# Two-layer conditioned transformer with differential attention, convolution branch and gated FFN

A Trainium2 kernel in Tile, and a series of changes to it. Each change is traced through the code, then its result is given.

Each operand of `gemm` is split into a rounded F32R high part and a remainder, and `gemm` accumulates their products in PSUM tiles of tag `mm`. `Stream` loads weights by DMA into `wraw` tiles, copies the high part on ScalarE and subtracts on VectorE. Python generators interleave independent parts of the work: `weave` mixes projections, transposes and the convolution branch, and `boundary` overlaps the end of one block with the norm and first projections of the next. SBUF tiles of the `slots` pool have one slot per tag, reused by successive owners. Tile derives the semaphores and the slot waits from the order in which the code writes and reads the tiles.

## The inputs

The reference program's inputs, by name, type and shape:

~~~text
x: float32 [1, 512, 1024]
c: float32 [1, 1024]
ctx: float32 [1, 256, 1024]
c_ctx: float32 [1024]
ada_w: float32 [2, 1024, 6144]
ada_b: float32 [2, 6144]
norm1_g: float32 [2, 1024]
norm2_g: float32 [2, 1024]
w_in: float32 [2, 1024, 8704]
sgu_ln_g: float32 [2, 512]
sgu_w: float32 [2, 4, 128, 128]
sgu_b: float32 [2, 4, 128]
q_norm_g: float32 [2, 64]
k_norm_g: float32 [2, 64]
lam_q1: float32 [2, 64]
lam_k1: float32 [2, 64]
lam_q2: float32 [2, 64]
lam_k2: float32 [2, 64]
subln_g: float32 [2, 128]
conv_w: float32 [2, 3, 512]
w_br_a: float32 [2, 512, 1024]
w_br_b: float32 [2, 1024, 1024]
w_br_c: float32 [2, 512, 1024]
w_out: float32 [2, 1024, 1024]
ffn_up: float32 [2, 1024, 5632]
ffn_conv_w: float32 [2, 3, 5632]
ffn_conv_b: float32 [2, 5632]
ffn_down: float32 [2, 2816, 1024]
~~~

## The kernel

This version passes the check below. Parts that the changes do not touch are left out, as marked.

~~~python
import math
from contextlib import ExitStack
from itertools import islice
import numpy as np
import concourse.bass as bass
import concourse.tile as tile
from concourse import mybir
from concourse.masks import make_identity
F32 = mybir.dt.float32
F32R = mybir.dt.float32r
I32 = mybir.dt.int32
AF = mybir.ActivationFunctionType
ALU = mybir.AluOpType
AX = mybir.AxisListType
PSUM = bass.MemoryType.PSUM
DRAM = bass.MemoryType.DRAM
NL, NC, T, D = 512, 256, 768, 1024
NH, QD, VD = 8, 64, 128
FF = 2816
NFT = FF // 128
EPS = 1e-6
GROUPS = [(0, 8), (8, 16), (16, 22)]
C_U, C_VS, C_Q, C_K, C_V, C_C, C_G = 0, 512, 1024, 2048, 3072, 4096, 5632
PC_ADAB, PC_N1, PC_N2, PC_CW, PC_FW, PC_FB, PC_SUB, PC_LNG = 0, 48, 56, 64, 76, 208, 252, 253
PC_N = 257
RW_QG, RW_KG, RW_QS, RW_KS, RW_LAM, RW_N = 0, 64, 128, 192, 256, 512
N_HALF = 2 * (NH * 3 + 12 + 4 + 4 + 24 + 8 + 8 + 8 + 44 + 24)
N_ADA = 4 * 24
N_LAST = 3
N_VS = 2
def weave(*gens, tick=lambda: None):
    act = [[g, 0.0, float(tot)] for g, tot in gens]
    while act:
# ... lines 34 to 40 left out
class Stream:
    def __init__(self, nc, dram, pool, rbufs, sbufs):
        self.nc, self.dram, self.pool = nc, dram, pool
        self.rbufs, self.sbufs = rbufs, sbufs
        self.lo_eng, self.late = nc.vector, False
        self.keys, self.loaded, self.split, self.done, self.want = [], 0, 0, 0, 0
        self.raw, self.hl, self.pend = {}, {}, []
    def load_to(self, n):
        self.want = max(self.want, min(n, N_HALF))
        while self.loaded < min(self.want, self.done + self.rbufs):
            i = self.loaded
            t = self.pool.tile([128, 1024], F32, tag="wraw", bufs=self.rbufs, name="wraw")
            self.nc.sync.dma_start(t, self.dram[i])
            self.raw[i] = t
            self.loaded += 1
    def low(self, upto=N_HALF):
        while self.pend and self.pend[0][0] <= upto:
            i, raw, hi, lo = self.pend.pop(0)
            self.lo_eng.tensor_tensor(lo, raw, hi.bitcast(F32), ALU.subtract)
            self.done += 1
        self.load_to(0)
    def split_to(self, n):
        n = min(n, N_HALF)
        while self.split < n:
            i = self.split
            self.load_to(i + 1)
            if i not in self.raw:
                self.low()
            raw = self.raw.pop(i)
            hi = self.pool.tile([128, 1024], F32R, tag="whi", bufs=self.sbufs, name="whi")
            lo = self.pool.tile([128, 1024], F32R, tag="wlo", bufs=self.sbufs, name="wlo")
            self.nc.scalar.copy(hi, raw)
            self.pend.append((i, raw, hi, lo))
            self.hl[i] = (hi, lo)
            self.split += 1
            if not self.late:
                self.low()
    def take(self, *key, ahead=1):
        i = len(self.keys)
        self.keys.append(key)
        self.split_to(i + 1 + ahead)
        self.low(i)
        self.load_to(i + 1 + ahead + self.rbufs)
        return self.hl.pop(i)
    def ahead(self):
        i = len(self.keys) + 2
        self.split_to(i)
        self.load_to(i + self.rbufs)
class Raw:
    def __init__(self, nc, dram, pool, bufs):
        self.nc, self.dram, self.pool, self.bufs, self.limit = nc, dram, pool, bufs, 0
        self.keys, self.loaded, self.raw = [], 0, {}
    def load_to(self, n):
        while self.loaded < min(n, self.limit):
            i = self.loaded
            t = self.pool.tile([128, 1024], F32, tag="araw", bufs=self.bufs, name="araw")
            self.eng.dma_start(t, self.dram[i])
            self.raw[i] = t
            self.loaded += 1
    def start(self, pool, chunks, bufs, eng):
        self.eng = eng
        self.pool, self.bufs = pool, bufs
        self.limit = len(self.keys) + 4 * chunks
        self.load_to(len(self.keys) + min(bufs, 2))
    def take(self, *key):
        i = len(self.keys)
        self.keys.append(key)
        self.load_to(i + 1)
        return self.raw.pop(i)
class Net:
    def __init__(self, tc, d, out):
        self.tc, self.nc, self.d, self.out = tc, tc.nc, d, out
        self.later, self.pre, self.cp, self.defer = [], {}, {}, None
        self.bg = iter(())
        self.np = 0
        self.sq_eng = self.nc.vector
    def rsqrt(self, pool, v, n, tag):
        y = pool.tile([128, n], F32, tag=tag + "y", bufs=1, name="rsy")
        t = pool.tile([128, n], F32, tag=tag + "t", bufs=1, name="rst")
        nv = pool.tile([128, n], F32, tag=tag + "n", bufs=1, name="rsn")
        self.rsqrt_in(y, v, t, nv)
        return y
    def rsqrt_in(self, y, v, t, nv):
        for _ in self.rsqrt_ops(y, v, t, nv):
            pass
    def rsqrt_ops(self, y, v, t, nv):
        nc = self.nc
# ... lines 128 to 139 left out
    def tick(self, n):
        for _ in islice(self.bg, n):
            pass
    def split(self, hi, lo, x):
        self.nc.scalar.copy(hi, x)
        self.nc.vector.tensor_tensor(lo, x, hi.bitcast(F32), ALU.subtract)
    def gemm(self, w, ks, xs, segs, pss, c0=0, first=True, last=True):
        nc = self.nc
        hi, lo = w
        n = len(ks)
        for i, k in enumerate(ks):
            hh = hi[:, (c0 + k) * 128:(c0 + k + 1) * 128]
            hl = lo[:, (c0 + k) * 128:(c0 + k + 1) * 128]
            xh, xl = xs[k]
            st, sp = first and i == 0, last and i == n - 1
            for (o, m, _), ps in zip(segs, pss):
                nc.tensor.matmul(ps[:, :m], lhsT=hh, rhs=xh[:, o:o + m], start=st, stop=False)
# ... lines 157 to 159 left out
    def fm(self, key, ks=None, xs=None, segs=None, w=None, c0=0, ahead=True):
        segs = segs or self.segs
        w = w or self.ws.take(*key)
        pss = [self.mm.tile([128, 512], F32, tag="mm", name="mm") for _ in segs]
# ... lines 164 to 168 left out
    def flush(self):
        todo, self.later = self.later, []
        for f in todo:
            f()
    def ada_fin(self, cols, l, n):
        for s, c in enumerate(cols):
            self.nc.vector.tensor_tensor(self.mod[l][s][:, 4 * n:4 * n + 4], c,
                                         self.pc[l][:, PC_ADAB + 4 * n:PC_ADAB + 4 * n + 4], ALU.add)
    def ada_pe(self, l, n):
        nc = self.nc
        ps = self.ad.tile([128, 512], F32, tag="ad", name="ad")
        for q in range(8):
# ... lines 181 to 184 left out
            if q % 2:
                self.ast.load_to(len(self.ast.keys) + self.ast.bufs)
            if q < 7:
                yield 1000
        rows = self.small.tile([2, 512], F32, tag="adarow", bufs=1, name="adarow")
        nc.scalar.copy(rows, ps[0:2, :])
        yield 1000
        def fin():
            pt = self.ad.tile([128, 512], F32, tag="ad", name="ad")
            for i in range(4):
                nc.tensor.transpose(pt[:, 2 * i:2 * i + 2], rows[:, i * 128:(i + 1) * 128], self.ident[0:2, 0:2])
            pv = pt[:, 0:8].rearrange("p (i s) -> p s i", s=2)
            self.ada_fin([pv[:, s, :] for s in range(2)], l, n)
        yield fin
    def ada_dve(self, l, n):
        nc = self.nc
        ns = 2 if l == 0 or n < 4 else 1
        acc = [self.ast.pool.tile([128, 512], F32, tag=f"aacc{s}", bufs=2, name="aacc") for s in range(ns)]
# ... lines 203 to 215 left out
        def fin():
            pt = self.ad.tile([128, 512], F32, tag="ad", name="ad")
# ... lines 218 to 223 left out
    def ada_rows(self, pool):
        self.srow = pool.tile([128, 1024, 2], F32, tag="srow", bufs=1, name="srow")
        self.nc.gpsimd.dma_start(self.srow.rearrange("p k s -> p (k s)"), self.sscr[0:1, :].to_broadcast([128, 2048]))
        self.junk = lambda: pool.tile([128, 512], F32, tag="junk", bufs=1, name="junk")
    def ada_t(self, l, n):
        nc = self.nc
        ns = 2 if l == 0 or n < 4 else 1
        acc = self.small.tile([128, 3, 4], F32, tag="aacc", bufs=2, name="aacc")
# ... lines 232 to 259 left out
    def scales(self, l, which):
        ns = 2 if l == 0 or which == 0 else 1
        b0 = 24 * which
        return [(self.small.tile([128, 8], F32, tag=f"A{s}", bufs=2, name="acol"), self.mod[l][s][:, b0:b0 + 8])
                for s in range(ns)]
    def scales_set(self, sc, l, which, c0=0, c1=8):
        g = (PC_N1, PC_N2)[which]
        for s, (a, _) in enumerate(sc):
            self.nc.vector.scalar_tensor_tensor(a[:, c0:c1], self.mod[l][s][:, 24 * which + 8 + c0:24 * which + 8 + c1],
                                                1.0, self.pc[l][:, g + c0:g + c1], ALU.add, ALU.mult)
    def sq_acc(self, pool, k, x, o, m):
        nc = self.nc
        if k == 0:
            if o == 0:
                self.acc = pool.tile([128, T], F32, tag="nacc", bufs=1, name="nacc")
            nc.scalar.activation(self.acc[:, o:o + m], x, AF.Square)
        else:
            if self.defer is None:
                s = pool.tile([128, T], F32, tag="nsq", bufs=2, name="nsq")[:, :m]
            else:
                s = pool.tile([128, 256], F32, tag="nsb", bufs=2, name="nsb")[:, :m]
# ... lines 281 to 286 left out
    def norm_stat(self, o, m, bg=False):
        nc = self.nc
        nb = m // 128
        ps = self.ad.tile([128, 512], F32, tag="ad", name="st")
        for b in range(nb):
            nc.tensor.matmul(ps[:, b:b + 1], lhsT=self.acc[:, o + b * 128:o + (b + 1) * 128],
                             rhs=self.ones[:, 0:1], start=True, stop=True)
        v = self.small.tile([128, nb], F32, tag=f"nv{nb}", bufs=2, name="nv")
        nc.vector.tensor_scalar(v, ps[:, 0:nb], 1.0 / D, EPS, ALU.mult, ALU.add)
        if not bg:
            return self.rsqrt(self.small, v, nb, f"n{nb}")
        y, t, nv = (self.small.tile([128, nb], F32, tag=f"n{nb}{c}", bufs=1, name="rs") for c in "ytn")
        self.bg = self.rsqrt_ops(y, v, t, nv)
        return y
    def norm_rows(self, dst, r, m):
        nc = self.nc
        ps = self.ad.tile([128, 512], F32, tag="ad", name="st")
        for b in range(m // 128):
            nc.tensor.matmul(ps[:, b * 128:(b + 1) * 128], lhsT=r[:, b:b + 1].to_broadcast([128, 128]),
                             rhs=self.ident, start=True, stop=True)
        nc.scalar.copy(dst, ps[:, :m])
    def norm_h(self):
        self.h = []
        for k in range(8):
            hh = self.slots.tile([128, T], F32R, tag=f"H{2 * k}", name="hh")
            hl = self.slots.tile([128, T], F32R, tag=f"H{2 * k + 1}", name="hl")
            self.h.append((hh, hl))
    def norm_apply(self, tmp, sc, xs, rb, seg, cut=8, pre=False):
        nc = self.nc
        o, m, s = seg
        a, b = sc[s]
        def scaled(k):
            t = tmp()[:, :m]
            nc.vector.scalar_tensor_tensor(t, xs[k], a[:, k:k + 1], rb, ALU.mult, ALU.mult)
            return t
        t = scaled(0)
        if pre:
            yield
        for k in range(8):
            t = t or scaled(k)
            hh, hl = (q[:, o:o + m] for q in self.h[k])
            nc.scalar.activation(hh, t, AF.Identity, bias=b[:, k:k + 1])
            t1 = scaled(k + 1) if k + 1 not in (cut, 8) else None
            self.tick(2)
            nc.vector.scalar_tensor_tensor(hl, t, b[:, k:k + 1], hh.bitcast(F32), ALU.add, ALU.subtract)
            self.tick(1)
            t = t1
            yield
    def halves(self, pkeys, segs, evac):
        ws, pss = [], []
        def step(k, part, which=None):
            o = part[0]
            for i, key in enumerate(pkeys):
                if which not in (None, i):
                    continue
                if len(ws) == i:
                    ws.append(self.ws.take(*key, ahead=0))
                    pss.append({})
                j = min(len(segs) - 1, 1 if o else 0)
                if j not in pss[i]:
                    pss[i][j] = self.mm.tile([128, 512], F32, tag="mm", name="mm")
                ps = pss[i][j] if j else pss[i][0][:, o:]
                self.gemm(ws[i], [k], self.h, [part], [ps], first=(k == 0), last=(k == 7))
        def finish(part, k0):
            n = len(pkeys)
            for i, key in enumerate(pkeys):
                for k in range(k0 if type(k0) is int else k0[i], 8):
                    step(k, part, i)
                evac(key, [pss[i][j] for j in sorted(pss[i])])
                if i < n - 1:
                    self.ws.split_to(len(self.ws.keys) + i + 1)
                    self.ws.load_to(len(self.ws.keys) + i + 1 + self.ws.rbufs)
        return step, finish
    def startup(self, xp, xt, load_x, pkeys, evac):
# ... lines 361 to 368 left out
        rb = xp.tile([128, T], F32, tag="rb", bufs=1, name="rb")
        ada = self.ada_chunks(self.ada_pe, [(0, 2), (0, 0)])
        g3, g1 = (self.ada_chunks(f, [(0, n)]) for f, n in ((self.ada_dve, 3), (self.ada_pe, 1)))
        def two(*gs):
            for g in gs:
                next(g)
                next(g)
# ... lines 376 to 398 left out
        tmp = lambda: xp.tile([128, T], F32, tag="nsq", bufs=2, name="nt")
# ... lines 400 to 406 left out
        for k in range(4):
# ... lines 408 to 411 left out
            if k:
                step(k - 1, pa, 1)
            if k == 1:
                self.ws.split_to(3)
        step(3, pa, 1)
        two(g3)
        two(g1)
        for k in range(4):
            next(gb)
            for i in range(3):
                step(k, pb, i)
            if k:
                two(g3)
                if k == 3:
                    for _ in g3:
                        pass
                two(g1)
        step(0, pa, 2)
        step(1, pa, 2)
        for _ in g1:
            pass
        step(2, pa, 2)
        step(3, pa, 2)
        self.scales_set(sc, 0, 0, 4, 8)
        next(ga)
        for k in range(4, 8):
            step(k, pa, 0)
            step(k, pa, 1)
            next(ga if k < 7 else gb)
        for k in range(4, 8):
            if k < 7:
                next(gb)
            step(k, pa, 2)
        self.ws.low()
        self.ws.late = False
        finish(pb, 4)
    def parts(self):
        return [(0, 512, 0), (512, 256, 1)] if len(self.segs) == 2 else [(0, 256, 0), (256, 256, 0)]
    def boundary(self, pool, l, which, xt, pkeys, segs, evac, tail, xb=None, tmpb=None):
        parts = self.parts()
        (ao, am, _), (bo, bm, _) = parts
        sc = self.scales(l, which)
        self.scales_set(sc, l, which)
        both = xb is None
        tmp = lambda: pool.tile([128, T], F32, tag="nsq", bufs=2, name="nt")
        rb = pool.tile([128, T], F32, tag="rb", bufs=1, name="rb")
        rbb = rb[:, bo:bo + bm] if both else xb[8]
        xa = [x[:, ao:ao + am] for x in xt]
        todo = []
        tkeys, ks, xs, resid = tail
        self.ws.late = True
        ws = [self.ws.take(*key, ahead=0 if i else len(tkeys) - 1) for i, key in enumerate(tkeys)]
        m0 = 8 - len(tkeys)
        for i, w in enumerate(ws):
            ps = self.mm.tile([128, 512], F32, tag="mm", name="mm")
            self.gemm(w, ks, xs, [parts[0]], [ps])
            resid(m0 + i, parts[0], ps)
        for i, w in enumerate(ws):
            ps = self.mm.tile([128, 512], F32, tag="mm", name="mm")
            self.gemm(w, ks, xs, [parts[1]], [ps])
            todo.append(lambda i=i, ps=ps: resid(m0 + i, parts[1], ps))
            if i == 0:
                ra = self.norm_stat(ao, am)
                self.ws.split_to(len(self.ws.keys) + 1)
                self.defer = []
                todo.pop(0)()
                self.ws.low()
            if i == 1:
                self.norm_rows(rb[:, ao:ao + am], ra, am)
                self.ws.split_to(len(self.ws.keys) + 2)
        self.norm_h()
        step, finish = self.halves(pkeys, segs, evac)
        ga = self.norm_apply(tmp, sc, xa, rb[:, ao:ao + am], parts[0])
        next(ga)
        self.ws.low()
        self.ws.split_to(len(self.ws.keys) + 3)
        l1, l2 = 1, 2
        for k in range(8):
            if k == 1:
                self.ws.low()
            if both:
                step(k, parts[0], 0)
                step(k, parts[0], 1)
                if k:
                    step(k - 1, parts[0], 2)
            else:
                for i, lag in enumerate((0, l1, l2)):
                    if k >= lag:
                        step(k - lag, parts[0], i)
            if todo:
                todo.pop(0)()
            if k < 7:
                next(ga)
            for f in self.defer:
                f()
            self.defer = []
            if k == 3:
                r = self.norm_stat(bo, bm, True)
            if k == 6 and both:
                self.tick(99)
                self.norm_rows(rbb, r, bm)
        self.tick(99)
        self.defer = None
        if both:
            step(7, parts[0], 2)
        else:
            finish(parts[0], (8, 8 - l1, 8 - l2))
            self.norm_rows(rbb, r, bm)
        self.ws.low()
        self.ws.late = False
        gb = self.norm_apply(tmp if both else tmpb, sc, [x[:, bo:bo + bm] for x in xt] if both else xb, rbb, parts[1])
        if both:
            for k in range(8):
                next(gb)
                for i, lag in enumerate((0, 2, 4)):
                    if k >= lag:
                        step(k - lag, parts[1], i)
            finish(parts[1], (8, 6, 4))
            gb = None
        return gb
    def attn_load(self, l):
        nc = self.nc
        rl = self.slots.tile([128, T], F32, tag="A7", name="rl")
        nc.gpsimd.dma_start(rl[:, 0:RW_N], self.d["rows"][l:l + 1, :].to_broadcast([128, RW_N]))
        cs = self.slots.tile([128, T], F32, tag="B0", name="cs")[:, 0:512].rearrange("p (i b c) -> p i b c", i=2, b=4)
        nc.gpsimd.dma_start(cs, self.d["rope"])
        return rl, cs
    def attn_setup(self, l, pool, rl, cs):
        nc = self.nc
        row = rl[:, 0:RW_N]
        self.cosg = pool.tile([128, 2, 8, 64], F32, tag="cosg", name="cosg")
        self.sing = pool.tile([128, 2, 8, 64], F32, tag="sing", name="sing")
        self.gqk = pool.tile([128, 2, 64], F32, tag="gqk", name="gqk")
# ... lines 545 to 553 left out
    def attn_lam(self, l, pool, rl):
# ... lines 555 to 559 left out
        ls = pool.tile([128, 2], F32, tag="ls", name="ls")
        nc.vector.tensor_reduce(ls, lt, AX.X, ALU.add)
        nc.scalar.activation(ls, ls, AF.Exp)
        self.neglam = self.small.tile([128, 1], F32, tag="neglam", bufs=2, name="neglam")
        lam_init = 0.8 - 0.6 * math.exp(-0.3 * l)
        nc.vector.tensor_scalar(self.neglam, ls[:, 1:2], ls[:, 0:1], -lam_init, ALU.subtract, ALU.add)
    def qk_proj(self, l, h, pool, st):
# ... lines 567 to 569 left out
        zs = pool.tile([128, 2, 6, 128], F32, tag="zs", bufs=1, name="zs")
        ss = pool.tile([128, 3, 8], F32, tag="ss", bufs=1, name="ss")
        def stats(c):
            q0 = 0 if l == 0 or c < 2 else 1
            sq = pool.tile([128, 2, 256], F32, tag="rt", bufs=2, name="sq")
            nc.scalar.activation(sq[:, q0:], zs[:, q0:, 2 * c:2 * c + 2, :].rearrange("p q b c -> p q (b c)"), AF.Square)
            nc.vector.tensor_reduce(ss[:, c, 4 * q0:], sq[:, q0:].rearrange("p q (s c) -> p (q s) c", c=64), AX.X, ALU.add)
        for b in range(6 if l == 0 else 4):
            ps = self.mm.tile([128, 512], F32, tag="mm", name="mm")
# ... lines 579 to 594 left out
        if l == 1:
            ps = self.mm.tile([128, 512], F32, tag="mm", name="mm")
# ... lines 597 to 606 left out
            kc = pool.tile([128, 2, 4, 64], F32, tag="ry", bufs=2, name="kc").rearrange("p q s c -> p (q s c)")[:, :256]
            nc.scalar.copy(kc, ps[:, :256])
            def kc_tr():
                pt = self.mm.tile([128, 512], F32, tag="mm", name="mmT")
                for b in range(2):
                    nc.tensor.transpose(pt[:, b * 128:(b + 1) * 128], kc[:, b * 128:(b + 1) * 128], self.ident)
                nc.scalar.copy(zs[:, 1, 4:6, :], pt[:, :256].rearrange("p (b c) -> p b c", b=2))
                stats(2)
# ... lines 615 to 617 left out
    def qk_norm(self, l, h, pool, st):
        nc = self.nc
        ssf = st["ss"].rearrange("p c s -> p (c s)")
        if l == 1:
            nc.vector.memset(ssf[:, 16:20], 1.0)
        nc.vector.tensor_scalar(ssf, ssf, 1.0 / QD, EPS, ALU.mult, ALU.add)
        st["r"] = self.rsqrt(pool, ssf, 24, "qk")
    def qk_rope(self, l, c, pool, st):
# ... lines 626 to 631 left out
        yt = pool.tile([128, 2, 4, 64], F32, tag="ry", bufs=2, name="ry")
        y = yt[:, q0:]
        if c < 2:
            t2 = pool.tile([128, 2, 4, 64], F32, tag="rt", bufs=2, name="rt")
# ... lines 636 to 643 left out
    def qk_hl(self, yt, q0, pool):
        nc = self.nc
        qs = None
        if q0 == 0:
            qs = pool.tile([128, 4, 128], F32R, tag="qs", bufs=2, name="qs")
            nc.scalar.copy(qs[:, :, 0:64], yt[:, 0])
            nc.vector.tensor_tensor(qs[:, :, 64:128], yt[:, 0], qs[:, :, 0:64].bitcast(F32), ALU.subtract)
        ks = pool.tile([128, 4, 128], F32R, tag="ks", bufs=2, name="ks")
# ... lines 652 to 654 left out
    def qk_tr(self, l, h, pool, st):
        nc = self.nc
        qT = pool.tile([128, 2, 2, T], F32R, tag="qT", bufs=1, name="qT")
        kT = [self.slots.tile([128, T], F32R, tag=f"B{1 + a}", name="kT") for a in range(2)]
        y = self.qk_rope(l, 2, pool, st)
        yield 1500
        for c in range(3):
            qs, ks = st.pop(("rope", c))
            t0 = c * 256
            for v, src in enumerate((qs, ks)):
                if src is None:
                    continue
                pt = self.mm.tile([128, 512], F32R, tag="mm", name="mmT")
# ... lines 668 to 683 left out
    def v_proj(self, l, h, pool, st):
        nc = self.nc
        w = self.ws.take("v", l, h)
        zv = self.slots.tile([128, T], F32, tag="B0", name="zv")
        for o, m, _ in ((0, 512, 0), (512, 256, 1)):
            ps = self.mm.tile([128, 512], F32, tag="mm", name="mm")
# ... lines 690 to 693 left out
            if o:
                self.ws.ahead()
            nc.scalar.copy(zv[:, o:o + m], ps[:, :m])
            yield 2.6 * m
        st["zv"] = zv
    def v_tr(self, l, h, pool, st):
        nc = self.nc
        zv = st["zv"]
        vh = pool.tile([128, 6, 128], F32R, tag="vh", bufs=1, name="vh")
        vl = pool.tile([128, 6, 128], F32R, tag="vl", bufs=1, name="vl")
        st["vh"], st["vl"] = vh, vl
        for b0, nb in ((0, 4), (4, 2)):
            pt = self.mm.tile([128, 512], F32, tag="mm", name="mmT")
            for b in range(nb):
                nc.tensor.transpose(pt[:, b * 128:(b + 1) * 128], zv[:, (b0 + b) * 128:(b0 + b + 1) * 128], self.ident)
            pv = pt[:, :nb * 128].rearrange("p (b e) -> p b e", b=nb)
            nc.scalar.copy(vh[:, b0:b0 + nb, :], pv)
            nc.vector.tensor_tensor(vl[:, b0:b0 + nb, :], pv, vh[:, b0:b0 + nb, :].bitcast(F32), ALU.subtract)
            yield 430
    def c_first(self, key, pss, segs):
        _, l, b, i = key
        nc = self.nc
        if b == 1:
            self.cp[i] = self.slots.tile([128, T], F32, tag=("A4", "A5")[i], name="cp")
        for (o, m, _), ps in zip(segs, pss):
            p = self.cp[i][:, o:o + m]
            if b == 1:
                nc.scalar.copy(p, ps[:, :m])
            else:
                nc.vector.tensor_tensor(p, p, ps[:, :m], ALU.mult)
    def c_fill(self, l, pool, scr):
# ... lines 725 to 728 left out
        def half(b, i, evac, kind="c", mid=None):
            w = self.ws.take(kind, l, b, i) if kind == "c" else self.ws.take(kind, l, i)
            for o, m, _ in segs:
                ps = self.mm.tile([128, 512], F32, tag="mm", name="mm")
                for q in range(4):
                    self.gemm(w, [2 * q, 2 * q + 1], self.h, ((o, m, 0),), (ps,), first=(q == 0), last=(q == 3))
                    if mid and q == 2:
                        mid((o, m, 0))
                    if q == 3:
                        if o == segs[-1][0]:
                            self.ws.ahead()
                        evac(o, m, ps)
                    yield 2.6 * m
        def mul(dst):
            def f(o, m, ps):
                nc.vector.tensor_tensor(dst[:, o:o + m], dst[:, o:o + m], ps[:, :m], ALU.mult)
            return f
        ps = self.cp
        def first(i):
            ps[i] = self.slots.tile([128, T], F32, tag="B7", name="cp")
            return half(1, i, lambda o, m, q: nc.scalar.copy(ps[i][:, o:o + m], q[:, :m]))
        for i in range(4):
            if i > 1:
                yield first(i)
            if i:
                yield half(2, i, mul(ps[i]))
            c = pool().tile([128, T], F32, tag="cc", bufs=1, name="cc")
            def conv(seg):
                self.conv(c, ps[i], [pc[:, PC_CW + 4 * j + i:PC_CW + 4 * j + i + 1] for j in range(3)], None, [seg])
            yield half(0, i, mul(c), mid=conv)
            nc.sync.dma_start(scr[i][:, :n], c[:, :n])
        self.vg = []
        for i in range(N_VS):
            v = self.slots.tile([128, T], F32, tag=("B0", "B7")[i], name="vg")
            self.vg.append(v)
            yield half(0, i, lambda o, m, q: nc.scalar.copy(v[:, o:o + m], q[:, :m]), "vs")
    def scores(self, pool, st, t0, k0, nk):
        nc = self.nc
        mn = self.small.tile([128, 2], F32, tag="mn", bufs=2, name="mn")
        col = t0 // 128 * 8 + st["h"]
        sm = self.sm0[:, col:col + 1], self.small.tile([128, 1], F32, tag="sm", bufs=2, name="sm")
        p, ss = [], []
        for a in range(2):
            if a == 0 or nk > 512:
                s = self.sp.tile([128, 1024], F32, tag="S", name="S")
            c0 = a * nk if nk <= 512 else 0
            for v in range(2):
                for o in range(0, nk, 512):
                    m = min(512, nk - o)
                    nc.tensor.matmul(s[:, c0 + o:c0 + o + m], lhsT=st["q"][:, v, a, t0:t0 + 128],
                                     rhs=st["k"][a][:, k0 + o:k0 + o + m], start=(v == 0), stop=(v == 1))
            ss.append(s[:, c0:c0 + nk])
        if nk <= 256:
            nc.vector.tensor_reduce(mn, s[:, :2 * nk].rearrange("p (a k) -> p a k", a=2), AX.X, ALU.min)
        for a in range(2):
            if nk > 256:
                nc.vector.tensor_reduce(mn[:, a:a + 1], ss[a], AX.X, ALU.min)
            if self.np % 3 < 2:
                pa = self.slots.tile([128, T], F32, tag=f"B{3 + 2 * (self.np % 3) + a}", name="pa")
            else:
                pa = pool.tile([128, T], F32, tag=f"p{a}", bufs=1, name="pa")
            nc.scalar.activation(pa[:, :nk], ss[a], AF.Exp, bias=mn[:, a:a + 1], scale=-1.0,
                                 accum_out=sm[a])
            p.append(pa)
        self.np += 1
        return p, sm, nk
    def combine(self, p, sm, nk):
        nc = self.nc
        rc = self.small.tile([128, 1], F32, tag="rc", bufs=2, name="rc")
        nc.vector.reciprocal(rc, sm[1])
        c1 = self.small.tile([128, 1], F32, tag="c1", bufs=2, name="c1")
        nc.vector.scalar_tensor_tensor(c1, sm[0], self.neglam, rc, ALU.mult, ALU.mult)
        nc.vector.scalar_tensor_tensor(p[1][:, :nk], p[1][:, :nk], c1, p[0][:, :nk], ALU.mult, ALU.add)
        return p[1]
    def to_at(self, st, a, nk, j, pool):
        nc = self.nc
        if j == 0:
            st["ah"] = pool.tile([128, 6, 256], F32R, tag="ah", bufs=1, name="ah")
            st["al"] = pool.tile([128, 6, 256], F32R, tag="al", bufs=1, name="al")
        for b0 in range(0, nk // 128, 4):
            nb = min(4, nk // 128 - b0)
            pt = self.mm.tile([128, 512], F32, tag="mm", name="mmT")
# ... lines 811 to 814 left out
            dl = st["al"][:, b0:b0 + nb, j * 128:j * 128 + 128]
            nc.scalar.copy(dh, pv)
            nc.vector.tensor_tensor(dl, pv, dh.bitcast(F32), ALU.subtract)
    def av(self, st, kt0, nkt, yb, t0):
        nc = self.nc
        po = self.mm.tile([128, 512], F32, tag="mm", name="mmT")
        for i in range(nkt):
# ... lines 822 to 824 left out
            nc.tensor.matmul(po[:, :256], lhsT=vl, rhs=st["ah"][:, i, :], start=False, stop=(i == nkt - 1))
        nc.scalar.copy(yb[:, t0:t0 + 256], po[:, :256])
    def attn(self, l, h, pool, st):
        yb = self.slots.tile([128, T], F32, tag=f"A{h}", name="yb")
        self.yb[h] = yb
        seq = [(0, 0, T), (128, 0, T), (256, 0, T), (384, 0, T)]
        if l == 0:
            seq += [(512, 512, NC), (640, 512, NC)]
        n = len(seq)
        sc, am = {}, {}
        cost = self.attn_costs(l)
        for i in range(n + 4):
            left = cost[i]
            if i >= 4 and (i - 4) % 2:
                tt, kk, nn = seq[i - 4]
                self.av(st, kk // 128, nn // 128, yb, tt - 128)
# ... lines 841 to 850 left out
            yield left
    @staticmethod
    def attn_costs(l):
        return [1500] * 4 + [2500] * 4 if l else [2000] * 10
    def subln(self, l, pool):
# ... lines 856 to 860 left out
        zsel = pool.tile([128, T], F32R, tag="yk", name="zsel")
        nc.vector.memset(zsel.bitcast(F32)[:, 0:256], 0.0)
        nc.vector.memset(zsel.bitcast(F32)[:, 127:128], 1.0)
        def square(h):
            q = self.slots.tile([128, T], F32, tag=("B6", "B1")[h % 2], name="ssq")
            nc.scalar.activation(q[:, :n], self.yb[h][:, :n], AF.Square)
            hi = pool.tile([128, T], F32R, tag="yk", name="sqh")
            lo = pool.tile([128, T], F32R, tag="yk", name="sql")
# ... lines 869 to 873 left out
        pss = [self.ad.tile([128, 512], F32, tag="ad", name="ssum") for _ in segs]
        for h in range(8):
            if h < 3:
                square(h + 5)
            for i, w in enumerate(sq.pop(h)):
                for (o, m, _), ps in zip(segs, pss):
                    nc.tensor.matmul(ps[:, :m], lhsT=zsel[:, 127 - h:255 - h], rhs=w[:, o:o + m],
                                     start=(h == 0 and i == 0), stop=(h == 7 and i == 1))
            yield 700
        v = pool.tile([128, T], F32, tag="yk", name="srs")
# ... lines 884 to 886 left out
        pt = self.ad.tile([128, 512], F32, tag="ad", name="ssum")
        for b in range(nb):
            nc.tensor.transpose(pt[:, b * 8:b * 8 + 8], v[0:8, b * 128:(b + 1) * 128], self.ident[0:8, 0:8])
        v2 = pool.tile([128, T], F32, tag="yk", name="srs")
        vv, w, t, nv = (v2[:, 64 * i:64 * i + 8 * nb] for i in range(4))
        y = pool.tile([128, T], F32, tag="yk", name="sry")[:, :n].rearrange("p (b c) -> p b c", c=128)
# ... lines 893 to 900 left out
        rr = self.slots.tile([128, T], F32R, tag="B7", name="rr")
        for o, m, _ in segs:
            pt = self.ad.tile([128, 512], F32, tag="ad", name="ssum")
            for b in range(m // 128):
                nc.tensor.transpose(pt[:, b * 128:(b + 1) * 128], y[:, o // 128 + b, :], self.ident)
            nc.scalar.copy(rr[:, o:o + m], pt[:, :m])
            nc.vector.tensor_tensor(rr[32:40, o:o + m], pt[32:40, :m], rr[32:40, o:o + m].bitcast(F32), ALU.subtract)
        self.rr = rr
    def subln_apply(self):
        nc = self.nc
        for h in range(8):
            sel = self.sel2[:, h:h + 1].to_broadcast([128, 128])
            for o, m, _ in self.segs:
                ps = self.mm.tile([128, 512], F32, tag="mm", name="mm")
# ... lines 915 to 917 left out
            yield 15000
    def conv(self, dst, src, w, bias, segs, srcs=None):
        nc = self.nc
        for i, (o, m, _) in enumerate(segs):
            s = src[:, o:o + m] if srcs is None else srcs[i][:, :m]
            if bias is None:
                nc.scalar.activation(dst[:, o:o + m], s, AF.Identity, scale=w[1])
            else:
                nc.scalar.activation(dst[:, o:o + m], s, AF.Identity, scale=w[1], bias=bias)
            nc.vector.scalar_tensor_tensor(dst[:, o + 1:o + m], s[:, :m - 1], w[0], dst[:, o + 1:o + m],
                                           ALU.mult, ALU.add)
            nc.vector.scalar_tensor_tensor(dst[:, o:o + m - 1], s[:, 1:], w[2], dst[:, o:o + m - 1],
                                           ALU.mult, ALU.add)
    def load_c(self, l, pool, scr):
# ... lines 932 to 934 left out
        def load(i):
            c = self.slots.tile([128, T], F32, tag=("B0", "B2", "B3", "B0")[i], name="cl")
            self.nc.gpsimd.dma_start(c[:, :n], scr[i][:, :n])
            cl.append(c)
# ... lines 939 to 941 left out
        for i in range(4):
            c = cl[i]
            yh = pool.tile([128, T], F32R, tag="yk", name="yh")
            yl = pool.tile([128, T], F32R, tag="yk", name="yl")
# ... lines 946 to 950 left out
    def branch_a(self, l, pool):
# ... lines 952 to 956 left out
        wst = pool.tile([128, 4, 128], F32, tag="wst", name="wst")
        nc.gpsimd.dma_start(wst, self.d["wst"][l])
        bb = pool.tile([128, 4, 128], F32, tag="bb", name="bb")
# ... lines 960 to 963 left out
        for i in range(N_VS, 4):
            pv = self.fm(("vs", l, i))
            v = self.slots.tile([128, T], F32, tag=f"B{i}", name="vg")
# ... lines 967 to 970 left out
        vt = pool.tile([128, 6, 512], F32, tag="vt", name="vt")
        mv = pool.tile([128, 6, 2], F32, tag="mv", name="mv")
        self.ya = []
        us = {}
        def ugate(g):
            pu = self.fm(("u", l, g))
            u = self.slots.tile([128, T], F32, tag=("B4", "B5")[g % 2], name="ug")
            for (o, m, _), ps in zip(segs, pu):
                nc.scalar.activation(u[:, o:o + m], ps[:, :m], AF.Gelu_apprx_tanh)
            us[g] = u
        ugate(0)
        yield 7800
        for b in range(nb):
            pt = self.mm.tile([128, 512], F32, tag="mm", name="mm")
# ... lines 985 to 987 left out
            st6 = pool.tile([128, 6], F32, tag="st6", bufs=2, name="st6")
            nc.vector.bn_stats(st6, vt[:, b, :])
            nc.vector.bn_aggr(mv[:, b, :], st6)
        ve = pool.tile([128, nb], F32, tag="ve", name="ve")
# ... lines 992 to 997 left out
        for g in range(4):
            mx = self.slots.tile([128, T], F32, tag=("B6", "B1")[g % 2], name="mx")
            lng = pc[:, PC_LNG + g:PC_LNG + g + 1]
            for o, m, _ in segs:
                ps = self.mm.tile([128, 512], F32, tag="mm", name="mm")
# ... lines 1003 to 1010 left out
            yh = pool.tile([128, T], F32R, tag="yk", name="yh")
            yl = pool.tile([128, T], F32R, tag="yk", name="yl")
# ... lines 1013 to 1023 left out
    def gate(self, l, b, j, pool):
        nc = self.nc
        pg = self.fm(("g", l, b, j))
        s = pool.tile([128, T], F32, tag="t1", bufs=2, name="sg")
        for (o, m, _), ps in zip(self.segs, pg):
            nc.scalar.activation(s[:, o:o + m], ps[:, :m], AF.Sigmoid)
        return s
    def merge_ac(self, l, pool):
# ... lines 1032 to 1035 left out
        for j in range(8):
# ... lines 1037 to 1042 left out
            mp = self.slots.tile([128, T], F32, tag=f"B{j}", name="mp")
# ... lines 1044 to 1051 left out
    def merge_b(self, l, pool):
# ... lines 1053 to 1056 left out
        for h in range(8):
            yh = pool.tile([128, T], F32R, tag="yk", name="ybh")
            yl = pool.tile([128, T], F32R, tag="yk", name="ybl")
# ... lines 1060 to 1062 left out
        for j in range(8):
# ... lines 1064 to 1069 left out
            mh = self.slots.tile([128, T], F32R, tag=f"A{j}", name="mh")
            ml = self.slots.tile([128, T], F32R, tag=f"B{j}", name="ml")
            self.split(mh[:, :n], ml[:, :n], sb[:, :n])
            self.m.append((mh, ml))
            yield 7800
    def residual(self, dst, x, ps, g, j, seg):
        _, m, s = seg
        self.nc.vector.scalar_tensor_tensor(dst, ps[:, :m], self.mod[self.l][s][:, g + j:g + j + 1], x,
                                            ALU.mult, ALU.add)
    def w_out(self, l, pool, xt):
        def resid(j, p, ps):
            x = xt[j][:, p[0]:p[0] + p[1]]
            self.residual(x, x, ps, 16, j, p)
            self.sq_acc(pool, j, x, *p[:2])
# ... lines 1084 to 1088 left out
    def up(self, pool, l, v, j, pu):
        pc = self.pc[l]
        c = pool.tile([128, T], F32, tag=f"c{v}", bufs=2, name="cv")
# ... lines 1092 to 1095 left out
    def ffn(self, l, pool, resid):
# ... lines 1097 to 1100 left out
        for gi, (j0, j1) in enumerate(GROUPS):
            act = []
            for j in range(j0, j1):
# ... lines 1104 to 1113 left out
                def glu(cs=cs, i=j - j0):
                    nc.gpsimd.tensor_tensor(cs[1][:, :n], cs[1][:, :n], cs[0][:, :n], ALU.mult)
                    ah = self.slots.tile([128, T], F32R, tag=f"A{i}", name="ah")
                    al = self.slots.tile([128, T], F32R, tag=f"B{i}", name="al")
                    self.split(ah[:, :n], al[:, :n], cs[1][:, :n])
                    act.append((ah, al))
# ... lines 1120 to 1126 left out
            for w in ws:
                pds.append([self.mm.tile([128, 512], F32, tag="mm", name="mm") for _ in segs])
# ... lines 1129 to 1141 left out
    def run(self):
        tc, nc, d = self.tc, self.nc, self.d
        S_FULL, S_LAT = ((0, 512, 0), (512, 256, 1)), ((0, 512, 0),)
        def psum_all():
            es = ExitStack()
            self.ad = es.enter_context(tc.tile_pool(name="ad", bufs=2, space=PSUM))
            self.mm = es.enter_context(tc.tile_pool(name="mm", bufs=6, space=PSUM))
            return es
        def run(g):
            for _ in g:
                pass
        with tc.tile_pool(name="const", bufs=1) as const, tc.tile_pool(name="w", bufs=1) as wp, \
                tc.tile_pool(name="slots", bufs=1) as slots, tc.tile_pool(name="scr", bufs=1, space=DRAM) as scr:
            self.slots, self.small = slots, const
            cc = const.tile([128, 8, 2], F32, name="cc")
            nc.scalar.dma_start(cc, d["cc"])
            self.silu = const.tile([128, 8, 2], F32, name="silu")
            nc.scalar.activation(self.silu, cc, AF.Silu)
            self.sscr = scr.tile([1, 2048], F32, name="sscr")
# ... lines 1161 to 1163 left out
            self.ident = const.tile([128, 128], F32, name="ident")
            make_identity(nc, self.ident)
            self.identr = const.tile([128, 128], F32R, name="identr")
            nc.scalar.copy(self.identr, self.ident)
            self.sel2 = const.tile([128, 8], F32R, name="sel2")
            nc.vector.tensor_tensor(self.sel2, self.ident[:, 0:8], self.ident[:, 32:40], ALU.add)
            self.ones = const.tile([128, 128], F32, name="ones")
            nc.vector.memset(self.ones, 1.0)
            self.pc, self.mod = [], []
            for l in range(2):
                t = const.tile([128, PC_N], F32, name=f"pc{l}")
                nc.scalar.dma_start(t, d["pcol"][l])
                self.pc.append(t)
                self.mod.append([const.tile([128, 48], F32, name=f"mod{l}{s}") for s in range(2)])
            xscr = scr.tile([8, 128, NL], F32, name="xscr")
            cscr = self.cscr = scr.tile([4, 128, T], F32, name="cscr")
            self.yb = [None] * 8
            self.sm0 = const.tile([128, 48], F32, name="sm0")
            xpool = tc.tile_pool(name="x0", bufs=1)
# ... lines 1183 to 1185 left out
            def load_x():
                t = xp.tile([128, T], F32, tag=f"x{len(xt)}", name="x")
                nc.sync.dma_start(t, d["xT"][len(xt)])
                xt.append(t)
# ... lines 1190 to 1195 left out
            for l in range(2):
# ... lines 1197 to 1199 left out
                if l:
                    gb = self.boundary(xp, l, 0, xt, ckeys(l), segs, lambda key, pss: self.c_first(key, pss, S_LAT), self.tail, xb,
                                       lambda: ap.tile([128, 512], F32, tag="rt", bufs=2, name="nt"))
# ... lines 1203 to 1207 left out
                with tc.tile_pool(name="attn", bufs=1) as ap, tc.tile_pool(name="pmm", bufs=4, space=PSUM) as self.mm, \
                        tc.tile_pool(name="ps", bufs=2, space=PSUM) as self.sp:
# ... lines 1210 to 1239 left out
                    def turn(h):
                        weave((self.qk_tr(l, h, ap, st[h]), 6800), (fill(1), chalf), tick=tick)
                        run(self.v_tr(l, h, ap, st[h]))
# ... lines 1243 to 1263 left out
                self.subg = const.tile([128, 1], F32, tag="subg", bufs=1, name="subg")
                nc.vector.tensor_scalar(self.subg, self.pc[l][:, PC_SUB:PC_SUB + 1], 1.0 - lam_init, None, ALU.mult)
                with tc.tile_pool(name="yk", bufs=16) as yk:
                    class PP:
                        def __init__(self, tmp):
                            self.tmp = tmp
                        def tile(self, shape, dt, tag=None, bufs=None, name=None):
                            if tag == "yk":
                                return yk.tile(shape, dt, tag=tag, name=name)
                            return self.tmp.tile(shape, dt, tag=tag, bufs=bufs or 1, name=name)
                    with tc.tile_pool(name="tmpa", bufs=1) as tmp:
                        pp = PP(tmp)
                        weave((self.branch_a(l, pp), 62000 - 7800 * N_VS), (self.subln(l, pp), 20000))
                    with tc.tile_pool(name="tmpb", bufs=1) as tmp:
                        pp = PP(tmp)
                        def merge():
                            yield from self.merge_ac(l, pp)
                            yield from self.merge_b(l, pp)
# ... lines 1282 to 1284 left out
                xpool = tc.tile_pool(name=f"x{l + 1}", bufs=1)
# ... lines 1286 to 1288 left out
                for k in range(8):
                    t = xp.tile([128, T], F32, tag=f"x{k}", name="x")
# ... lines 1291 to 1293 left out
                with tc.tile_pool(name="ff", bufs=1) as fp:
                    def evac(key, pss):
                        self.pre[key[2:]] = self.up(fp, l, *key[2:], pss)
                    self.boundary(xp, l, 1, xt, [("up", l, 0, 0), ("up", l, 1, 0), ("up", l, 0, 1)], self.segs, evac, tail)
                    xb = []
                    def resid(mt, s, ps, last, l=l):
                        o, m, _ = s
                        x = y = xt[mt][:, o:o + m]
                        if last and l == 0 and o:
                            if not xb:
                                for tag in ("A6", "B6", "B7"):
                                    t = slots.tile([128, T], F32, tag=tag, name="xb")
# ... lines 1306 to 1322 left out
def build(nc, shapes):
    d = {n: nc.dram_tensor(n, s, F32, kind="ExternalInput").ap() for n, s in shapes.items()}
    out = nc.dram_tensor("outT", (8, 128, NL), F32, kind="ExternalOutput").ap()
# ... lines 1326 to 1330 left out
SHAPES = {
# ... lines 1332 to 1334 left out
def d_perm():
    return np.array([a * 32 + s * 16 + f for s in range(2) for a in range(2) for f in range(16)])
# ... lines 1337 to 1346 left out
def ktile(a):
    k, n = a.shape[0] // 128, a.shape[1]
    return a.reshape(k, 128, n).transpose(1, 0, 2).reshape(128, k * n)
# ... lines 1350 to 1385 left out
def cols(a):
    return a.reshape(-1, 128).T
# ... lines 1388 to 1428 left out
~~~

## The check

Each version is built for the chip and then run in the instruction-level simulator with its race detector on. The run must end, and the outputs must be finite and agree with the reference within bounds. A version can fail by a data race (a PSUM bank conflict among them), a semaphore race, a deadlock, NaN or inf, wrong values, a read of memory that it has not written, or a refusal by the build. The simulator fills memory that was never written with NaN and refuses most reads of bytes that still belong to an earlier tile. Tile gives a tile its slot at its first write; tiles of one tag take their slots in the order in which the code first writes them, while other ready work may be reordered; a deadlock over slots is found when the kernel is built.

## Change 1, to the kernel above

~~~diff
--- before.py
+++ after.py
@@ -484,28 +484,27 @@
         ga = self.norm_apply(tmp, sc, xa, rb[:, ao:ao + am], parts[0])
         next(ga)
         self.ws.low()
-        self.ws.split_to(len(self.ws.keys) + 3)
-        l1, l2 = 1, 2
+        l1, l2 = 1, 3
         for k in range(8):
             if k == 1:
                 self.ws.low()
             if both:
                 step(k, parts[0], 0)
                 step(k, parts[0], 1)
-                if k:
-                    step(k - 1, parts[0], 2)
+                if k >= l2:
+                    step(k - l2, parts[0], 2)
             else:
                 for i, lag in enumerate((0, l1, l2)):
                     if k >= lag:
                         step(k - lag, parts[0], i)
-            if todo:
+            if todo and k in (2, 3):
                 todo.pop(0)()
             if k < 7:
                 next(ga)
             for f in self.defer:
                 f()
             self.defer = []
-            if k == 3:
+            if k == 4:
                 r = self.norm_stat(bo, bm, True)
             if k == 6 and both:
                 self.tick(99)
@@ -513,7 +512,8 @@
         self.tick(99)
         self.defer = None
         if both:
-            step(7, parts[0], 2)
+            for k in range(8 - l2, 8):
+                step(k, parts[0], 2)
         else:
             finish(parts[0], (8, 8 - l1, 8 - l2))
             self.norm_rows(rbb, r, bm)
~~~

In `boundary` the change drops a `split_to` call, lags the third projection by three k tiles, runs the remaining `todo` entries at k 2 and 3, and moves `norm_stat` to k 4. Two things are to be checked: whether every deferred residual and square reaches `self.acc` before `norm_stat` reads it, and whether the third weight, now split inside `take`, gets `whi` and `wlo` slots without a circular wait.

`todo` receives one closure per tail key, and the pass with `i == 0` pops one at once. With `N_LAST = 3` tail keys two are left, and `if todo and k in (2, 3)` pops both. `for f in self.defer:` runs in the same trip and executes what the popped residual deferred. `norm_stat(bo, bm, True)` is written at the end of trip 4, so those writes of `self.acc` precede its matmuls in the code, and Tile orders the read behind them. `self.tick(99)` drains `rsqrt_ops` before either `norm_rows`.

The third weight is taken at k 3. The list `ws` keeps three tail weights live through both tail loops, which needs three `whi` and three `wlo` slots. The first two projections hold two later, so the third weight waits at most for a tail weight, and every tail `gemm` is written before the k loop. `self.ws.low()` before the k loop has emptied `pend`, and `take` calls `low(i)` before the matmuls.

Trips 3 to 7 add k tiles 0 to 4. `range(8 - l2, 8)`, or `finish` starting at `8 - l2`, adds 5, 6 and 7.

Verdict: it passes the check.

Result: the version passed the check.

## Change 2, on top of change 1

~~~diff
--- before.py
+++ after.py
@@ -491,8 +491,8 @@
             if both:
                 step(k, parts[0], 0)
                 step(k, parts[0], 1)
-                if k >= l2:
-                    step(k - l2, parts[0], 2)
+                if k:
+                    step(k - 1, parts[0], 2)
             else:
                 for i, lag in enumerate((0, l1, l2)):
                     if k >= lag:
~~~

Inside the k loop of `boundary`, where `both` is true, the change runs the third projection one k tile behind the others instead of `l2` tiles behind. Two things are to be checked: whether the loop and the trailing `range(8 - l2, 8)` calls together accumulate each k tile into `pss[2][0]` exactly once, and whether the third weight, now taken at k 1, finds free `whi` and `wlo` slots.

The call with pkeys `("up", l, 0, 0), ("up", l, 1, 0), ("up", l, 0, 1)` passes no `xb`, so `both` is true. In the loop `if k:` now calls `step(k - 1, parts[0], 2)` for k 1 to 7, which covers k tiles 0 to 6. After the loop, `for k in range(8 - l2, 8):` still has `l2` equal to 3 and calls `step` for 5, 6 and 7. That makes ten calls for eight k tiles: 5 and 6 come twice.

`step` passes `first=(k == 0)`, so only k tile 0 starts the group. The Trainium skill's PSUM page says that a matmul without `first_mm` adds where the written bit is set. The second products of k tiles 5 and 6 are therefore added again into `pss[2][0]`.

At k 1 `self.ws.low()` runs first, and all tail matmuls are written before the loop, so the third `take` waits at most for a tail weight's `whi` and `wlo` slots. Nothing waits in a circle. `evac` hands the finite but wrong sum for `("up", l, 0, 1)` to `up` in both layers, and the output is wrong.

Verdict: it gives wrong values.

Result: the version gave wrong values.

~~~text
output 0 (1, 512, 1024): relative error 1.874e-01 (under 2e-2 is asked for); farthest at (0, 20, 67): 79.7933578491211 for 365.2268981933594
~~~

## Change 3, to the kernel above

This one passes the check and is taken as given; later changes start from it.

~~~diff
--- before.py
+++ after.py
@@ -111,7 +111,7 @@
     def __init__(self, tc, d, out):
         self.tc, self.nc, self.d, self.out = tc, tc.nc, d, out
         self.later, self.pre, self.cp, self.defer = [], {}, {}, None
-        self.bg = iter(())
+        self.bg = self.convs = iter(())
         self.np = 0
         self.sq_eng = self.nc.vector
     def rsqrt(self, pool, v, n, tag):
@@ -752,11 +752,24 @@
                 yield first(i)
             if i:
                 yield half(2, i, mul(ps[i]))
-            c = pool().tile([128, T], F32, tag="cc", bufs=1, name="cc")
-            def conv(seg):
+            g = self.slots.tile([128, T], F32, tag="A6" if i < 3 else "A7", name="cg")
+            def conv(c, seg, g=g, i=i):
+                o, m, _ = seg
                 self.conv(c, ps[i], [pc[:, PC_CW + 4 * j + i:PC_CW + 4 * j + i + 1] for j in range(3)], None, [seg])
-            yield half(0, i, mul(c), mid=conv)
-            nc.sync.dma_start(scr[i][:, :n], c[:, :n])
+                nc.vector.tensor_tensor(c[:, o:o + m], c[:, o:o + m], g[:, o:o + m], ALU.mult)
+                if seg is segs[-1]:
+                    nc.sync.dma_start(scr[i][:, :n], c[:, :n])
+            def convs(conv=conv):
+                c = pool().tile([128, T], F32, tag="cc", bufs=1, name="cc")
+                for seg in segs:
+                    yield conv(c, seg)
+            def gate(i=i, g=g, convs=convs):
+                yield from half(0, i, lambda o, m, q: nc.scalar.copy(g[:, o:o + m], q[:, :m]))
+                self.convs = convs()
+                if i == 3:
+                    for _ in self.convs:
+                        pass
+            yield gate()
         self.vg = []
         for i in range(N_VS):
             v = self.slots.tile([128, T], F32, tag=("B0", "B7")[i], name="vg")
@@ -848,6 +861,8 @@
                 sc[i] = self.scores(pool, st, *seq[i])
             if 0 <= i - 1 < n:
                 am[i - 1] = self.combine(*sc.pop(i - 1))
+            if i in (1, 2):
+                next(self.convs, None)
             yield left
     @staticmethod
     def attn_costs(l):
~~~

## Change 4, on top of change 3

~~~diff
--- before.py
+++ after.py
@@ -752,7 +752,7 @@
                 yield first(i)
             if i:
                 yield half(2, i, mul(ps[i]))
-            g = self.slots.tile([128, T], F32, tag="A6" if i < 3 else "A7", name="cg")
+            g = self.slots.tile([128, T], F32, tag="A6" if i < 3 else "B0", name="cg")
             def conv(c, seg, g=g, i=i):
                 o, m, _ = seg
                 self.conv(c, ps[i], [pc[:, PC_CW + 4 * j + i:PC_CW + 4 * j + i + 1] for j in range(3)], None, [seg])
@@ -763,13 +763,11 @@
                 c = pool().tile([128, T], F32, tag="cc", bufs=1, name="cc")
                 for seg in segs:
                     yield conv(c, seg)
-            def gate(i=i, g=g, convs=convs):
-                yield from half(0, i, lambda o, m, q: nc.scalar.copy(g[:, o:o + m], q[:, :m]))
-                self.convs = convs()
-                if i == 3:
-                    for _ in self.convs:
-                        pass
-            yield gate()
+            yield half(0, i, lambda o, m, q: nc.scalar.copy(g[:, o:o + m], q[:, :m]))
+            self.convs = convs()
+            if i == 3:
+                for _ in self.convs:
+                    pass
         self.vg = []
         for i in range(N_VS):
             v = self.slots.tile([128, T], F32, tag=("B0", "B7")[i], name="vg")
~~~

The change moves the last `g` from `A7` to `B0` and sets `self.convs` when `c_fill` is resumed after the gate's `half`, not inside a `gate` generator. Two things are to be checked: whether `g`, `zv` and `vg` can take turns in `B0` without a circular wait, and whether each `self.convs`, set at that later point, is exhausted before it is replaced or its `cp[i]` slot is needed.

`zv` keeps `B0` until `v_tr` transposes it, and `turn` writes `run(self.v_tr(l, h, ap, st[h]))` after the weave with `fill(1)`. A last `g` copied in such a weave waits for transposes written behind it, a second fault. `c_fill` reaches that gate two units after `first(3)`, so the other place is met first.

After the gate of i = 2, `self.convs = convs()` runs only when `c_fill` is resumed, and the same resume goes on to `yield first(i)` for i = 3. `turn` weaves that unit with `qk_tr` alone. The `next(self.convs, None)` calls stand in `attn`, which needs `v_tr`'s output and follows it.

`first(3)` copies into a `cp` of tag `B7`. `slots` has one slot per tag, and `cp[2]` holds it until `conv` reads it. The copy is on ScalarE, and `conv` begins with `nc.scalar.activation` behind it; `tc.manual_schedule()` in `build` makes ScalarE issue its instructions in the order written. The copy's two `ps` tiles stay in `mm`, PSUM copies behind it stall, the four slots fill, and `v_tr` cannot get its `pt`: the build deadlocks.

Verdict: it deadlocks.

Result: the version deadlocked.

~~~text
DeadlockException: Deadlock detected!
Tile cp_4238 (needed by I-4300, InstTensorCopy from kernel.py::749) is waiting for a slot of tag 'B7' of pool 'slots' (bufs=1); all of that tag's slots are held by cp_2282.
Tile mmT_4350 (needed by I-4351, InstMatmult from kernel.py::708) is waiting for a slot of tag 'mm' of pool 'pmm' (bufs=4); all of that tag's slots are held by mmT_4308, mmT_4316, mm_4239, mm_4301.
If the tiles on a line above must be live at the same time, raise bufs= for their tag or give some of them another tag.
  line 1437, in kernel: net = build(nc, SHAPES)
  line 1339, in build: with tile.TileContext(nc) as tc:
~~~
